# Depthwise convolution of the conformer mixer: taps redistributed over VectorE, GpSimd and TensorE, PSUM accumulators for the VectorE taps, and diagonal matrices built ahead of the first FFN

A Trainium2 kernel in Tile, reviewed for correctness before it was run.

## The reference

~~~python
import jax, jax.numpy as jnp
from jax import lax
import numpy as np
D_MODEL = 1024
BATCH = 1
SEQ = 256
DEPTH = 2
CHUNK = 64
N_MIXERS = 2
N_CONV_LAYERS = (DEPTH + 1) // 2
N_MLA_LAYERS = DEPTH // 2
D_FF = 2816
FFN_RES_WEIGHT = 0.5
CONV_WIDTH = 31
N_HEADS = 8
QK_NOPE = 128
QK_ROPE = 64
V_HEAD = 128
Q_LORA = 512
KV_LORA = 256
ROPE_THETA = 10000.0
Q_BLOCK = 128
RMS_EPS = 1e-6
POS_OFFSET_MAX = 65536
kernel_name = "hybrid_conformer_conv_mla_macaron"
def rmsnorm(x, g):
    xf = x.astype(jnp.float32)
    y = xf * lax.rsqrt(jnp.mean(xf * xf, axis=-1, keepdims=True) + RMS_EPS) * g.astype(jnp.float32)
    return y.astype(x.dtype)
def swiglu_ffn(h, w1, w3, w2):
    return (jax.nn.silu(h @ w1) * (h @ w3)) @ w2
def conv_module(h, w_pw1, w_dw, g_norm, w_pw2):
    u = h @ w_pw1
    a, b = jnp.split(u, 2, axis=-1)
    u = a * jax.nn.sigmoid(b)
    u = lax.conv_general_dilated(
        u, w_dw[:, None, :].astype(u.dtype), window_strides=(1,),
        padding=[(CONV_WIDTH - 1, 0)],
        dimension_numbers=("NWC", "WIO", "NWC"),
        feature_group_count=D_MODEL)
    u = jax.nn.silu(rmsnorm(u, g_norm))
    return u @ w_pw2
def apply_rope(x, cos, sin):
    half = x.shape[-1] // 2
    xf = x.astype(jnp.float32)
    x1, x2 = xf[..., :half], xf[..., half:]
    out = jnp.concatenate([x1 * cos - x2 * sin, x2 * cos + x1 * sin], axis=-1)
    return out.astype(x.dtype)
def mla(h, positions, w_a, g_q, g_kv, w_uq, w_ukv, w_o):
    a = h @ w_a
    c_q = rmsnorm(a[..., :Q_LORA], g_q)
    c_kv = rmsnorm(a[..., Q_LORA:Q_LORA + KV_LORA], g_kv)
    k_rope = a[..., Q_LORA + KV_LORA:]
    q = jnp.einsum("bsc,chd->bshd", c_q, w_uq)
    q_nope, q_rope = q[..., :QK_NOPE], q[..., QK_NOPE:]
    kv = jnp.einsum("bsc,chd->bshd", c_kv, w_ukv)
    k_nope, v = kv[..., :QK_NOPE], kv[..., QK_NOPE:]
    inv_freq = ROPE_THETA ** (-2.0 * jnp.arange(QK_ROPE // 2, dtype=jnp.float32) / QK_ROPE)
    ang = positions.astype(jnp.float32)[..., None] * inv_freq
    cos, sin = jnp.cos(ang), jnp.sin(ang)
    q_rope = apply_rope(q_rope, cos[:, :, None, :], sin[:, :, None, :])
    k_rope = apply_rope(k_rope, cos, sin)
    seq = h.shape[1]
    scale = (QK_NOPE + QK_ROPE) ** -0.5
    chunk_id = jnp.arange(seq) // CHUNK
    outs = []
    for blk in range(seq // Q_BLOCK):
        q0, q1 = blk * Q_BLOCK, (blk + 1) * Q_BLOCK
        s = (jnp.einsum("bqhd,bkhd->bhqk", q_nope[:, q0:q1], k_nope[:, :q1],
                        preferred_element_type=jnp.float32)
             + jnp.einsum("bqhr,bkr->bhqk", q_rope[:, q0:q1], k_rope[:, :q1],
                          preferred_element_type=jnp.float32)) * scale
        mask = chunk_id[q0:q1, None] >= chunk_id[None, :q1]
        s = jnp.where(mask[None, None], s, -jnp.inf)
        p = jax.nn.softmax(s, axis=-1).astype(v.dtype)
        outs.append(jnp.einsum("bhqk,bkhd->bqhd", p, v[:, :q1]))
    o = jnp.concatenate(outs, axis=1)
    return o.reshape(o.shape[0], seq, N_HEADS * V_HEAD) @ w_o
def setup_inputs(seed: int = 0) -> dict:
    key = jax.random.key(seed)
    ks = jax.random.split(key, 24)
    f32 = jnp.float32
    def w(k, shape, fan_in):
        return jax.random.normal(k, shape, f32) * (fan_in ** -0.5)
    def gain(k, shape):
        return 1.0 + 0.02 * jax.random.normal(k, shape, f32)
    x = jax.random.normal(ks[0], (BATCH, SEQ, D_MODEL), f32)
    offset = jax.random.randint(ks[1], (BATCH, 1), 0, POS_OFFSET_MAX, dtype=jnp.int32)
    positions = offset + jnp.arange(SEQ, dtype=jnp.int32)[None, :]
    return {
        "x": x,
        "positions": positions,
        "ffn_norm1": gain(ks[2], (DEPTH, D_MODEL)),
        "ffn1_w1": w(ks[3], (DEPTH, D_MODEL, D_FF), D_MODEL),
        "ffn1_w3": w(ks[4], (DEPTH, D_MODEL, D_FF), D_MODEL),
        "ffn1_w2": w(ks[5], (DEPTH, D_FF, D_MODEL), D_FF),
        "mix_norm": gain(ks[6], (DEPTH, D_MODEL)),
        "ffn_norm2": gain(ks[7], (DEPTH, D_MODEL)),
        "ffn2_w1": w(ks[8], (DEPTH, D_MODEL, D_FF), D_MODEL),
        "ffn2_w3": w(ks[9], (DEPTH, D_MODEL, D_FF), D_MODEL),
        "ffn2_w2": w(ks[10], (DEPTH, D_FF, D_MODEL), D_FF),
        "conv_w_pw1": w(ks[11], (N_CONV_LAYERS, D_MODEL, 2 * D_MODEL), D_MODEL),
        "conv_w_dw": w(ks[12], (N_CONV_LAYERS, CONV_WIDTH, D_MODEL), CONV_WIDTH),
        "conv_norm": gain(ks[13], (N_CONV_LAYERS, D_MODEL)),
        "conv_w_pw2": w(ks[14], (N_CONV_LAYERS, D_MODEL, D_MODEL), D_MODEL),
        "mla_w_a": w(ks[15], (N_MLA_LAYERS, D_MODEL, Q_LORA + KV_LORA + QK_ROPE), D_MODEL),
        "mla_q_norm": gain(ks[16], (N_MLA_LAYERS, Q_LORA)),
        "mla_kv_norm": gain(ks[17], (N_MLA_LAYERS, KV_LORA)),
        "mla_w_uq": w(ks[18], (N_MLA_LAYERS, Q_LORA, N_HEADS, QK_NOPE + QK_ROPE), Q_LORA),
        "mla_w_ukv": w(ks[19], (N_MLA_LAYERS, KV_LORA, N_HEADS, QK_NOPE + V_HEAD), KV_LORA),
        "mla_w_o": w(ks[20], (N_MLA_LAYERS, N_HEADS * V_HEAD, D_MODEL), N_HEADS * V_HEAD),
        "final_norm": gain(ks[21], (D_MODEL,)),
    }
def reference(x, positions, ffn_norm1, ffn1_w1, ffn1_w3, ffn1_w2, mix_norm, ffn_norm2,
              ffn2_w1, ffn2_w3, ffn2_w2, conv_w_pw1, conv_w_dw, conv_norm, conv_w_pw2,
              mla_w_a, mla_q_norm, mla_kv_norm, mla_w_uq, mla_w_ukv, mla_w_o, final_norm):
    h = x
    for i in range(DEPTH):
        h = h + FFN_RES_WEIGHT * swiglu_ffn(rmsnorm(h, ffn_norm1[i]), ffn1_w1[i], ffn1_w3[i], ffn1_w2[i])
        m = rmsnorm(h, mix_norm[i])
        j = i // N_MIXERS
        if i % N_MIXERS == 0:
            h = h + conv_module(m, conv_w_pw1[j], conv_w_dw[j], conv_norm[j], conv_w_pw2[j])
        else:
            h = h + mla(m, positions, mla_w_a[j], mla_q_norm[j], mla_kv_norm[j],
                        mla_w_uq[j], mla_w_ukv[j], mla_w_o[j])
        h = h + FFN_RES_WEIGHT * swiglu_ffn(rmsnorm(h, ffn_norm2[i]), ffn2_w1[i], ffn2_w3[i], ffn2_w2[i])
    return rmsnorm(h, final_norm)
_drawn_inputs = setup_inputs
def setup_inputs(seed=0):
    import zlib
    import numpy as np
    out = dict(_drawn_inputs(seed))
    spreads = {}
    factors = {'ffn_norm1': 4.755,
     'mix_norm': 4.206,
     'ffn_norm2': 5.764,
     'conv_norm': 3.963,
     'mla_q_norm': 8.0,
     'mla_kv_norm': 8.0,
     'final_norm': 2.762}
    for name, (base, spread) in spreads.items():
        noise = np.random.default_rng([zlib.crc32(name.encode()), seed]).standard_normal(out[name].shape)
        drawn = base * np.exp(spread * noise) if base else spread * noise
        out[name] = __import__('jax').numpy.asarray(drawn.astype(out[name].dtype))
    for name, factor in factors.items():
        out[name] = (out[name] * factor).astype(out[name].dtype)
    return out
~~~

## The kernel before

This version passed the check below.

~~~python
import math
from contextlib import ExitStack
import numpy as np
import concourse.bass as bass
import concourse.tile as tile
from concourse import mybir
from concourse.masks import make_identity
from concourse._compat import with_exitstack
F32 = mybir.dt.float32
F32R = mybir.dt.float32r
BF16 = mybir.dt.bfloat16
I32 = mybir.dt.int32
AF = mybir.ActivationFunctionType
ALU = mybir.AluOpType
AX = mybir.AxisListType
P = 128
D = 1024
S = 256
NT = S // P
KT = D // P
DFF = 2816
NF = DFF // P
HB = 2048
CHUNK = 64
TAPS = 31
PAD = TAPS - 1
H = 8
NOPE = 128
ROPE = 64
VH = 128
QL = 512
KVL = 256
THETA = 10000.0
EPS = 1e-6
RAW_BUFS = 3
W_BUFS = 4
WARM = 20
WARM_MS = 8
WARM_Z = 10
PIECES = 2
BEHIND = 6
CONV_CHUNKS = ((0, 1), (2, 3), (4, 5), (6, 7))
CONV_POOL = (((0, 17, 31),), ((2, 0, 31), (3, 0, 31)))
CONV_DVE = (((0, 0, 17), (1, 0, 31)), ((4, 0, 31), (7, 7, 31)))
CONV_PE = ((5, 0, 31), (7, 0, 7), (6, 0, 31))
CONV_ORDER = (1, 0, 5, 4, 7, 6, 2, 3)
SCALE = float((NOPE + ROPE) ** -0.5)
GCOL = {}
_n = 0
for _name, _w in (("ffn1_0", 8), ("ffn1_1", 8), ("mix_0", 8), ("mix_1", 8), ("ffn2_0", 8),
                  ("ffn2_1", 8), ("conv", 8), ("q", 4), ("kv", 2)):
    GCOL[_name] = _n
    _n += _w
NG = _n
def _parts(x, n, bits):
    out = []
    for _ in range(n):
        e = math.frexp(x)[1] - bits
        p = math.floor(x * 2.0 ** -e) * 2.0 ** e
        out.append(p)
        x -= p
    return out + [x]
@with_exitstack
def trunk(ctx: ExitStack, tc: tile.TileContext, x, pos, invf, gains, gfin, wdw,
          f1w13, f1w2, f2w13, f2w2, cw1, cw2, wa, wuq, wukv, wo, out):
    nc = tc.nc
    const = ctx.enter_context(tc.tile_pool(name="const", bufs=1))
    rawp = ctx.enter_context(tc.tile_pool(name="raw", bufs=RAW_BUFS))
    wp = ctx.enter_context(tc.tile_pool(name="w", bufs=W_BUFS))
    xp = ctx.enter_context(tc.tile_pool(name="x", bufs=1))
    tmp = ctx.enter_context(tc.tile_pool(name="tmp", bufs=2))
    small = ctx.enter_context(tc.tile_pool(name="small", bufs=4))
    ps = ctx.enter_context(tc.tile_pool(name="ps", bufs=1, space=bass.MemoryType.PSUM))
    n_uid = [0]
    def uid(s):
        n_uid[0] += 1
        return f"{s}_{n_uid[0]}"
    BANKS = {"A": 4, "B": 3, "C": 1}
    def bank(tag, name):
        return ps.tile([P, 512], F32, tag=tag, name=uid(name), bufs=BANKS[tag])
    blocks = []
    for i in range(2):
        for w13, w2 in ((f1w13, f1w2), (f2w13, f2w2)):
            for cc_ in range(6):
                for m in range(2):
                    blocks += [w13[i, m, 2 * cc_ + a_] for a_ in range(2 if cc_ < 5 else 1)]
            blocks += [w2[i, a_] for a_ in range(NF // 2)]
            if w13 is f1w13:
                if i == 0:
                    blocks += [cw1[a_] for a_ in range(8)] + [cw2[a_] for a_ in range(KT // 2)]
                else:
                    blocks += [wa[0], wa[1], wa[2][:, :1280], wa[3][:, :1280]]
                    blocks += [wuq[2], wuq[0], wukv[0], wukv[1], wuq[1]]
                    blocks += [wo[a_] for a_ in range(H // 2)]
    loaded = []
    n_used = [0]
    ahead_of = {}
    def order(ins, first):
        tc.add_manual_dep(ins.ins, first.name, mybir.DependencyInfo(
            mybir.DependencyClass.NoSync, mybir.DependencyReason.DATA), reason="order")
    def behind(ins):
        for first in ahead_of.get(ins.ins.engine, [])[-BEHIND:]:
            order(ins, first)
    def load(src, pieces=1, dmas=1):
        n = src.shape[-1]
        raw = rawp.tile([P, HB], F32, tag="raw", name=uid("raw"))
        hi = wp.tile([P, HB], F32R, tag="hi", name=uid("hi"))
        lo = wp.tile([P, HB], F32R, tag="lo", name=uid("lo"))
        if dmas == 1:
            nc.sync.dma_start(raw[:, :n], src)
        for i in range(pieces):
            c = slice(i * n // pieces, (i + 1) * n // pieces)
            if dmas > 1:
                nc.sync.dma_start(raw[:, c], src[:, c])
            behind(nc.scalar.copy(hi[:, c], raw[:, c]))
            behind(nc.vector.tensor_sub(lo[:, c], raw[:, c], hi[:, c].bitcast(F32)))
        return hi, lo
    def urgent(f):
        def g(*args, **kw):
            traced = nc.cur_bb.bb.instructions
            n = len(traced)
            with tc.high_priority():
                r = f(*args, **kw)
            last = {ins.engine: ins for ins in traced[n:]}
            for engine, ins in last.items():
                ahead_of.setdefault(engine, []).append(ins)
            return r
        return g
    def load_ahead(ahead=W_BUFS - 2):
        while len(loaded) < min(len(blocks), n_used[0] + ahead):
            loaded.append(load(blocks[len(loaded)], *((4, 4) if len(loaded) < 2 else (PIECES, 1))))
    def weights(n=1, more=True):
        out = []
        for _ in range(n):
            n_used[0] += 1
            if more:
                load_ahead()
            else:
                load_ahead(0)
            out.append(loaded[n_used[0] - 1])
        return out
    G = const.tile([P, NG], F32, name="G")
    nc.sync.dma_start(G, gains)
    h = [const.tile([P, D], F32, name=f"h{tb}") for tb in range(NT)]
    ident = const.tile([P, P], F32, name="ident")
    make_identity(nc, ident)
    neghalf = const.tile([P, 1], F32, name="neghalf")
    nc.gpsimd.memset(neghalf, -0.5)
    nc.scalar.activation(const.tile([P, 1], F32, name="silu"), neghalf, AF.Silu)
    still = const.tile([P, 256], BF16, name="still")
    nc.vector.memset(still, 0.0)
    def keep_warm(n, tag="C", after=None):
        b = bank(tag, "warm")
        for _ in range(n):
            mm = nc.tensor.matmul(b[:, :256], still[:, :P], still, start=True, stop=True)
            if after is not None:
                order(mm, after.ins)
    keep_warm(WARM)
    def mm3(o, ah, al, bh, bl, start, stop):
        nc.tensor.matmul(o, ah, bl, start=start, stop=False)
        nc.tensor.matmul(o, ah, bh, start=False, stop=False)
        nc.tensor.matmul(o, al, bh, start=False, stop=stop)
    def tbs(tb):
        return slice(tb * P, (tb + 1) * P)
    def rstd(src, n, name, scale_in=1.0):
        nh = n // 2
        ss = small.tile([P, 2], F32, tag="ss", name=uid("ss"))
        for i in range(2):
            junk = tmp.tile([P, 512], F32, tag="s", name=uid("junk"))
            nc.scalar.activation(junk[:, :nh], src[:, i * nh:(i + 1) * nh], AF.Square, scale=scale_in,
                                 accum_out=ss[:, i:i + 1])
        ms = small.tile([P, 2], F32, tag="ms", name=uid("ms"))
        nc.gpsimd.tensor_tensor(ms[:, 0:1], ss[:, 0:1], ss[:, 1:2], op=ALU.add)
        nc.gpsimd.tensor_scalar(ms[:, 1:2], ms[:, 0:1], 1.0 / n, EPS, op0=ALU.mult, op1=ALU.add)
        r = small.tile([P, 1], F32, tag="r", name=uid(name))
        nc.gpsimd.tensor_tensor(r, ms[:, 1:2], neghalf, op=ALU.pow)
        return r
    def transposed(src, q, n):
        b = bank("B", "tp")
        for j in range(n):
            nc.tensor.transpose(b[:, j * P:(j + 1) * P], src[:, (q + j) * P:(q + j + 1) * P], ident)
        return b
    @urgent
    def split_rows(src, q, n, gcol, dh, dl, tb):
        b = transposed(src, q, n)
        for j in range(n):
            k = q + j
            g = G[:, gcol + k:gcol + k + 1]
            nc.scalar.activation(dh[:, k, tbs(tb)], b[:, j * P:(j + 1) * P], AF.Copy, scale=g)
        for j in range(n):
            k = q + j
            g = G[:, gcol + k:gcol + k + 1]
            nc.vector.scalar_tensor_tensor(dl[:, k, tbs(tb)], b[:, j * P:(j + 1) * P], g,
                                           dh[:, k, tbs(tb)].bitcast(F32), op0=ALU.mult, op1=ALU.subtract)
    class Norm:
        def __init__(self, gname, half=False):
            self.col = GCOL[gname]
            self.half = half
            self.whole = False
            self.xh = xp.tile([P, KT, S], F32R, tag="Xh", name=uid("Xh"))
            self.xl = xp.tile([P, KT, S], F32R, tag="Xl", name=uid("Xl"))
            self.r = [None] * NT
            self.rh = [None] * NT
        def part(self, tb, q):
            split_rows(h[tb], 4 * q, 4, self.col, self.xh, self.xl, tb)
        @urgent
        def rms(self, tb):
            self.r[tb] = rstd(h[tb], D, "R")
            if self.half:
                r = small.tile([P, 1], F32, tag="rh", name=uid("rh"))
                nc.gpsimd.tensor_scalar(r, self.r[tb], 0.5, None, op0=ALU.mult)
                self.rh[tb] = r
        def early(self, i):
            if i == 1:
                self.part(0, 0)
            elif i == 2:
                self.part(0, 1)
                self.rms(0)
            elif i == 3:
                self.part(1, 0)
        def late(self):
            if not self.whole:
                self.part(1, 1)
                self.rms(1)
    class Final:
        def __init__(self, act):
            self.act = act
            self.gf = act.tile([P, D], F32, tag="gf", name="gf")
            nc.sync.dma_start(self.gf, gfin.partition_broadcast(P))
        def rows(self, tb):
            r = rstd(h[tb], D, "R")
            y = []
            for d in range(2):
                c = slice(d * 512, d * 512 + 512)
                t = self.act.tile([P, 512], F32, tag="hg", name=uid("hg"), bufs=4)
                nc.vector.tensor_mul(t, h[tb][:, c], self.gf[:, c])
                y.append(t)
            for d in range(2):
                c = slice(d * 512, d * 512 + 512)
                if d == 0:
                    nc.vector.tensor_scalar(y[d], y[d], r, None, op0=ALU.mult)
                else:
                    nc.scalar.activation(y[d], y[d], AF.Copy, scale=r)
                (nc.sync, nc.scalar)[d].dma_start(out[tbs(tb), c], y[d])
        def early(self, i):
            if i >= 2:
                self.rows(i - 2)
    class Rows:
        def __init__(self, zh, zl, nk):
            self.zh, self.zl, self.nk = zh, zl, nk
            self.o = {(tb, d): bank("A", "o") for tb in range(NT) for d in range(2)}
        def mm(self, part, i, tb, d):
            hi, lo = part
            for j in range(2):
                f = 2 * i + j
                c = slice(j * D + d * 512, j * D + d * 512 + 512)
                mm3(self.o[tb, d], self.zh[:, f, tbs(tb)], self.zl[:, f, tbs(tb)], hi[:, c], lo[:, c],
                    f == 0, f == self.nk - 1)
        def block(self, i):
            part, = weights()
            for tb in range(NT):
                for d in range(2):
                    self.mm(part, i, tb, d)
        def finish(self, rh, make_next, act):
            nb = self.nk // 2
            parts = weights(2)
            @urgent
            def add(tb, d):
                c = slice(d * 512, d * 512 + 512)
                if rh is None:
                    nc.vector.tensor_add(h[tb][:, c], self.o[tb, d], h[tb][:, c])
                else:
                    nc.vector.scalar_tensor_tensor(h[tb][:, c], self.o[tb, d], rh[tb], h[tb][:, c],
                                                   op0=ALU.mult, op1=ALU.add)
            nxt = None
            for i, (tb, d) in enumerate((tb, d) for tb in range(NT) for d in range(2)):
                for a, part in enumerate(parts):
                    self.mm(part, nb - 2 + a, tb, d)
                c = slice(d * 512, d * 512 + 512)
                add(tb, d)
                if nxt is None:
                    nxt = make_next(act)
                nxt.early(i)
            return nxt
    def ffn(X, make_next):
        with tc.tile_pool(name=uid("ffn"), bufs=1) as act:
            return ffn_in(act, X, make_next)
    def ffn_in(act, X, make_next):
        Gh = act.tile([P, NF, S], F32R, tag="Gh", name=uid("Gh"))
        Gl = act.tile([P, NF, S], F32R, tag="Gl", name=uid("Gl"))
        pend = []
        def flush():
            for c, tb, w, g in pend:
                b = transposed(g, 0, w // P)
                f = slice(4 * c, 4 * c + w // P)
                bv = b[:, :w].rearrange("p (j t) -> p j t", t=P)
                nc.scalar.copy(Gh[:, f, tbs(tb)], bv)
                nc.vector.tensor_sub(Gl[:, f, tbs(tb)], bv, Gh[:, f, tbs(tb)].bitcast(F32))
            pend.clear()
        for c in range(6):
            w = 512 if c < 5 else 256
            kn = HB // w
            u = {}
            for m in range(2):
                parts = weights(KT // kn, X.whole or c > 0 or m > 0)
                for tb in range(NT):
                    u[m, tb] = bank("A", "u")
                order = [(k, tb) for k in range(KT) for tb in range(NT)]
                if not (X.whole and c == 0 and m == 0):
                    order.sort(key=lambda t: (t[0] // kn, t[1]))
                if not X.whole and c == 0 and m == 0:
                    order.sort(key=lambda t: t[1])
                for i, (k, tb) in enumerate(order):
                    hi, lo = parts[k // kn]
                    j = k % kn
                    mm3(u[m, tb][:, :w], X.xh[:, k, tbs(tb)], X.xl[:, k, tbs(tb)], hi[:, j * w:(j + 1) * w],
                        lo[:, j * w:(j + 1) * w], k == 0, k == KT - 1)
                    if c == 0 and m == 0 and i == KT - 1:
                        X.late()
                        load_ahead()
                    if m == 0 and i == kn - 1:
                        flush()
            for tb in range(NT):
                s = tmp.tile([P, 512], F32, tag="s", name=uid("s"))
                nc.scalar.activation(s[:, :w], u[0, tb][:, :w], AF.Silu, scale=X.r[tb])
                g = tmp.tile([P, 512], F32, tag="g", name=uid("g"))
                nc.vector.tensor_mul(g[:, :w], s[:, :w], u[1, tb][:, :w])
                pend.append((c, tb, w, g))
        o = Rows(Gh, Gl, NF)
        for i in range(NF // 2 - 2):
            o.block(i)
            if i == 0:
                flush()
        return o.finish(X.rh, make_next, act)
    def conv(X, make_next):
        with tc.tile_pool(name="conv", bufs=1) as act:
            return conv_in(act, X, make_next)
    def conv_in(act, X, make_next):
        dw = const.tile([P, KT, TAPS], F32, name="dw")
        nc.sync.dma_start(dw, wdw)
        ones = const.tile([P, P], F32, name="ones")
        nc.gpsimd.memset(ones, 1.0)
        V = act.tile([P, KT, PAD + S], F32, tag="V", name="V")
        nc.gpsimd.memset(V[:, :, :PAD], 0.0)
        Y = act.tile([P, KT, S], F32, tag="Y", name="Y")
        diag = {}
        nd = 0
        for k, j0, j1 in CONV_PE:
            n = j1 - j0
            diag[k] = act.tile([P, 32 if n == TAPS else n, P], F32, tag=f"diag{nd}", name=uid("diag"))
            nd += 1
        def diagonals(i):
            k, j0, j1 = CONV_PE[i]
            for j in range(j0, j1, 4):
                n = min(4, j1 - j)
                behind(nc.gpsimd.tensor_tensor(diag[k][:, j - j0:j - j0 + n, :],
                                               ident.unsqueeze(1).to_broadcast([P, n, P]),
                                               dw[:, k, j:j + n].unsqueeze(2).to_broadcast([P, n, P]), op=ALU.mult))
        pend = []
        def flush():
            for ks, tb, v in pend:
                n = len(ks)
                b = transposed(v, 0, n)
                nc.scalar.copy(V[:, ks[0]:ks[0] + n, PAD + tb * P:PAD + (tb + 1) * P],
                               b[:, :n * P].rearrange("p (j t) -> p j t", t=P))
            pend.clear()
        @urgent
        def glu(u, n, tb):
            sg = tmp.tile([P, 512], F32, tag="s", name=uid("sg"))
            nc.scalar.activation(sg[:, :n], u[:, n:2 * n], AF.Sigmoid, scale=X.r[tb])
            v = tmp.tile([P, 512], F32, tag="g", name=uid("v"))
            nc.vector.scalar_tensor_tensor(v[:, :n], u[:, :n], X.r[tb], sg[:, :n], op0=ALU.mult, op1=ALU.mult)
            return v
        for i, ks in enumerate(CONV_CHUNKS):
            n = len(ks) * P
            w = 2 * n
            kn = HB // w
            parts = weights(len(ks), i > 0)
            u = [bank("A", "u") for _ in range(NT)]
            for tb in range(NT):
                for k in range(KT):
                    hi, lo = parts[k // kn]
                    j = k % kn
                    mm3(u[tb][:, :w], X.xh[:, k, tbs(tb)], X.xl[:, k, tbs(tb)], hi[:, j * w:(j + 1) * w],
                        lo[:, j * w:(j + 1) * w], k == 0, k == KT - 1)
                if tb == 0:
                    flush()
                    if i == 0:
                        X.late()
                        load_ahead()
                        for d in range(len(CONV_PE)):
                            diagonals(d)
                pend.append((ks, tb, glu(u[tb], n, tb)))
        flush()
        part = {}
        def in_turns(group):
            return sorted((((j - j0) / (j1 - j0), k, j, j == j0) for k, j0, j1 in group for j in range(j0, j1)))
        def taps_dve(group):
            for _, k, j, first in in_turns(group):
                v, w = V[:, k, j:j + S], dw[:, k, j:j + 1]
                if first:
                    nc.vector.tensor_scalar(Y[:, k, :], v, w, None, op0=ALU.mult)
                else:
                    nc.vector.scalar_tensor_tensor(Y[:, k, :], v, w, Y[:, k, :], op0=ALU.mult, op1=ALU.add)
        def taps_pool(group):
            y = {}
            for k, j0, j1 in group:
                y[k] = Y[:, k, :]
                if j1 - j0 < TAPS:
                    y[k] = act.tile([P, S], F32, tag=f"part{k}", name=uid("part"))
                    part[k] = y[k]
            for _, k, j, first in in_turns(group):
                v, w = V[:, k, j:j + S], dw[:, k, j:j + 1]
                if first:
                    nc.scalar.activation(y[k], v, AF.Copy, scale=w)
                else:
                    p = act.tile([P, S], F32, tag="prod", name=uid("prod"), bufs=6)
                    nc.scalar.activation(p, v, AF.Copy, scale=w)
                    nc.gpsimd.tensor_tensor(y[k], y[k], p, op=ALU.add)
        def taps_pe(k, j0, j1):
            b = bank("A", "y")
            for j in range(j0, j1):
                nc.tensor.matmul(b[:, :S], diag[k][:, j - j0, :], V[:, k, j:j + S], start=(j == j0),
                                 stop=(j == j1 - 1))
            if j1 - j0 < TAPS:
                part[k] = b[:, :S]
            else:
                nc.scalar.copy(Y[:, k, :], b[:, :S])
        load_ahead(W_BUFS)
        for item in CONV_PE[:-1]:
            taps_pe(*item)
        for group in CONV_POOL:
            taps_pool(group)
        for group in CONV_DVE:
            taps_dve(group)
        for k, p in part.items():
            nc.vector.tensor_add(Y[:, k, :], Y[:, k, :], p)
        msb = [bank(t, "ms") for t in "CB"]
        for i, k in enumerate(CONV_ORDER):
            if k == CONV_PE[-1][0]:
                taps_pe(*CONV_PE[-1])
            sq = act.tile([P, S], F32, tag="sq", name=uid("sq"), bufs=2)
            nc.scalar.activation(sq, Y[:, k, :], AF.Square)
            for tb in range(NT):
                last = nc.tensor.matmul(msb[tb][:, :1], sq[:, tbs(tb)], ones[:, :1], start=(i == 0),
                                        stop=(i == KT - 1))
        nc.scalar.activation(small.tile([P, 1], F32, tag="silu", name="silu2"), sq[:, :1], AF.Silu)
        keep_warm(WARM_MS, "A", last)
        ms = small.tile([P, NT], F32, tag="msc", name="msc")
        for tb in range(NT):
            nc.vector.tensor_scalar(ms[:, tb:tb + 1], msb[tb][:, :1], 1.0 / D, EPS, op0=ALU.mult, op1=ALU.add)
        rc = small.tile([P, NT], F32, tag="rc", name="rc")
        nc.gpsimd.tensor_tensor(rc, ms, neghalf.to_broadcast([P, NT]), op=ALU.pow)
        rb = bank("C", "rb")
        for tb in range(NT):
            dg = act.tile([P, P], F32, tag="dg", name=uid("dg"), bufs=2)
            nc.vector.tensor_scalar(dg, ident, rc[:, tb:tb + 1], None, op0=ALU.mult)
            last = nc.tensor.matmul(rb[:, tbs(tb)], ones, dg, start=True, stop=True)
        keep_warm(WARM_Z, "A", last)
        Z = act.tile([P, 2 * KT, S], F32R, tag="diag0", name="Z")
        Zh, Zl = Z[:, :KT, :], Z[:, KT:, :]
        for k in range(KT):
            z = act.tile([P, S], F32, tag="prod", name=uid("z"), bufs=6)
            nc.vector.tensor_mul(z, Y[:, k, :], rb[:, :S])
            g = G[:, GCOL["conv"] + k:GCOL["conv"] + k + 1]
            nc.scalar.activation(Zh[:, k, :], z, AF.Silu, scale=g)
            z2 = act.tile([P, S], F32, tag="prod", name=uid("z2"), bufs=6)
            nc.scalar.activation(z2, z, AF.Silu, scale=g)
            nc.vector.tensor_sub(Zl[:, k, :], z2, Zh[:, k, :].bitcast(F32))
        o = Rows(Zh, Zl, KT)
        for i in range(KT // 2 - 2):
            o.block(i)
        return o.finish(None, make_next, act)
    def rope_tables():
        pi = const.tile([P, NT], I32, name="pi")
        nc.sync.dma_start(pi, pos)
        fr = const.tile([P, 32], F32, name="fr")
        nc.sync.dma_start(fr, invf)
        pf = const.tile([P, NT], F32, name="pf")
        nc.vector.tensor_copy(pf, pi)
        ang = const.tile([P, NT, 32], F32, name="ang")
        for tb in range(NT):
            nc.vector.tensor_scalar(ang[:, tb, :], fr, pf[:, tb:tb + 1], None, op0=ALU.mult)
        a = ang.rearrange("p t f -> p (t f)")
        shape = [P, NT * 32]
        magic = 1.5 * 2.0 ** 23
        k = const.tile(shape, F32, name="turns")
        nc.vector.tensor_scalar(k, a, 1.0 / (2 * math.pi), magic, op0=ALU.mult, op1=ALU.add)
        nc.vector.tensor_scalar(k, k, -magic, None, op0=ALU.add)
        kh = const.tile(shape, F32, name="turns_h")
        nc.vector.tensor_scalar(kh, k, 1.0 / 2048, magic, op0=ALU.mult, op1=ALU.add)
        nc.vector.tensor_scalar(kh, kh, -magic, 2048.0, op0=ALU.add, op1=ALU.mult)
        kl = const.tile(shape, F32, name="turns_l")
        nc.vector.tensor_sub(kl, k, kh)
        r = const.tile(shape, F32, name="red")
        nc.vector.tensor_copy(r, a)
        for p in _parts(2 * math.pi, 3, 12):
            for kk in (kh, kl):
                nc.vector.scalar_tensor_tensor(r, kk, -p, r, op0=ALU.mult, op1=ALU.add)
        lim = 3.1415925
        nc.vector.tensor_scalar(r, r, -lim, lim, op0=ALU.max, op1=ALU.min)
        ra = const.tile(shape, F32, name="red_abs")
        nc.vector.tensor_scalar(ra, r, -1.0, None, op0=ALU.mult)
        nc.vector.tensor_max(ra, ra, r)
        nc.vector.tensor_scalar(ra, ra, -1.0, math.pi / 2, op0=ALU.mult, op1=ALU.add)
        cc = const.tile([P, NT, 2, 32], F32, name="cc")
        sn = const.tile([P, NT, 2, 32], F32, name="sn")
        r3 = r.rearrange("p (t f) -> p t f", f=32)
        ra3 = ra.rearrange("p (t f) -> p t f", f=32)
        for i in range(2):
            nc.scalar.activation(cc[:, :, i, :], ra3, AF.Sin)
        nc.scalar.activation(sn[:, :, 0, :], r3, AF.Sin, scale=-1.0)
        nc.scalar.activation(sn[:, :, 1, :], r3, AF.Sin)
        return cc, sn
    def rope(dst, src, n, cc, sn, tb):
        w = n * 64
        t1 = tmp.tile([P, 512], F32, tag="s", name=uid("rp1"))
        t2 = tmp.tile([P, 512], F32, tag="g", name=uid("rp2"))
        a = t1[:, :w].rearrange("p (n i f) -> p n i f", i=2, f=32)
        b = t2[:, :w].rearrange("p (n i f) -> p n i f", i=2, f=32)
        full = [P, n, 2, 32]
        nc.vector.tensor_tensor(a, src, cc[:, tb, :, :].unsqueeze(1).to_broadcast(full), op=ALU.mult)
        for i in range(2):
            nc.vector.tensor_tensor(b[:, :, i, :], src[:, :, 1 - i, :],
                                    sn[:, tb, i, :].unsqueeze(1).to_broadcast([P, n, 32]), op=ALU.mult)
        nc.vector.tensor_add(dst, t1[:, :w], t2[:, :w])
    def mla(X, make_next, cc, sn):
        with tc.tile_pool(name="mla", bufs=1) as act:
            return mla_in(act, X, make_next, cc, sn)
    def mla_in(act, X, make_next, cc, sn):
        R = X.r
        CQ = act.tile([P, H, S], F32R, tag="CQ", name="CQ")
        CQh, CQl = CQ[:, :4, :], CQ[:, 4:, :]
        CKh = act.tile([P, 2, S], F32R, tag="CKh", name="CKh")
        CKl = act.tile([P, 2, S], F32R, tag="CKl", name="CKl")
        KR = act.tile([P, S], F32, tag="KR", name="KR")
        mq = const.tile([P, P], BF16, name="mq")
        nc.gpsimd.memset(mq, 0.0)
        nc.gpsimd.memset(mq[0:1, :CHUNK], 1.0)
        mk = const.tile([P, CHUNK], BF16, name="mk")
        nc.gpsimd.memset(mk, 0.0)
        nc.gpsimd.memset(mk[0:1, :], -1e30)
        def low(parts, w, tb):
            u = bank("A", "a")
            for a in range(2):
                hi, lo = parts[a]
                for j in range(4):
                    k = 4 * a + j
                    mm3(u[:, :w], X.xh[:, k, tbs(tb)], X.xl[:, k, tbs(tb)], hi[:, j * w:(j + 1) * w],
                        lo[:, j * w:(j + 1) * w], k == 0, k == KT - 1)
            return u
        @urgent
        def normed(u, n, tb):
            r2 = rstd(u[:, :n], n, "r2", scale_in=R[tb])
            rr = small.tile([P, 1], F32, tag="rr", name=uid("rr"))
            nc.gpsimd.tensor_tensor(rr, r2, R[tb], op=ALU.mult)
            cn = act.tile([P, n], F32, tag=f"cn{n}", name=uid("cn"), bufs=2)
            nc.vector.tensor_scalar(cn, u[:, :n], rr, None, op0=ALU.mult)
            return cn
        def key_rope(u, tb):
            kx = act.tile([P, 64], F32, tag="kx", name=uid("kx"), bufs=2)
            nc.vector.tensor_scalar(kx, u[:, KVL:KVL + ROPE], R[tb], None, op0=ALU.mult)
            kd = act.tile([P, 2, 64], F32, tag="kd", name=uid("kd"), bufs=2)
            for i in range(2):
                rope(kd[:, i, :], kx.rearrange("p (n i f) -> p n i f", n=1, i=2), 1, cc, sn, tb)
            return kd.rearrange("p i f -> p (i f)")
        parts = weights(2, False)
        cq, ck, kd = [], [], []
        for tb in range(NT):
            u = low(parts, QL, tb)
            if tb == 0:
                X.late()
                load_ahead()
            cq.append(normed(u, QL, tb))
        parts = weights(2)
        for tb in range(NT):
            u = low(parts, KVL + ROPE, tb)
            ck.append(normed(u, KVL, tb))
            kd.append(key_rope(u, tb))
            split_rows(cq[tb], 0, 4, GCOL["q"], CQh, CQl, tb)
        QR = act.tile([P, 4, S], F32, tag="QR", name="QR")
        KN = xp.tile([P, H, S], F32, tag="Xh", name="KN")
        QN = xp.tile([P, H, S], F32, tag="Xl", name="QN")
        VV = act.tile([P, NT, H * VH], F32, tag="VV", name="VV")
        def nope(part, dst, nk, ch, cl, width, h0, heads):
            hi, lo = part
            for i in range(heads[0], heads[1], 2):
                b = bank("A", "nope")
                for e in range(2):
                    for k in range(nk):
                        c = slice(k * width + (i + e) * P, k * width + (i + e + 1) * P)
                        mm3(b[:, e * S:(e + 1) * S], hi[:, c], lo[:, c], ch[:, k, :], cl[:, k, :],
                            k == 0, k == nk - 1)
                nc.scalar.copy(dst[:, h0 + i:h0 + i + 2, :], b.rearrange("p (e t) -> p e t", t=S))
        (hi, lo), = weights()
        qr = []
        for tb in range(NT):
            u = bank("A", "qr")
            for k in range(4):
                mm3(u, CQh[:, k, tbs(tb)], CQl[:, k, tbs(tb)], hi[:, k * 512:(k + 1) * 512],
                    lo[:, k * 512:(k + 1) * 512], k == 0, k == 3)
            if tb == 0:
                for t in range(NT):
                    split_rows(ck[t], 0, 2, GCOL["kv"], CKh, CKl, t)
            q = act.tile([P, 512], F32, tag="cn512", name=uid("qrope"), bufs=2)
            rope(q, u.rearrange("p (n i f) -> p n i f", i=2, f=32), H, cc, sn, tb)
            qr.append(q)
        part, = weights()
        nope(part, QN, 4, CQh, CQl, 512, 0, (0, 4))
        for t in range(NT):
            b = transposed(kd[t], 0, 1)
            nc.scalar.copy(KR[:, tbs(t)], b[:, :P])
        for tb in range(NT):
            b = transposed(qr[tb], 0, 4)
            nc.scalar.copy(QR[:, :, tbs(tb)], b.rearrange("p (j t) -> p j t", t=P))
        kpart, = weights()
        nope(kpart, KN, 2, CKh, CKl, D, 0, (0, H))
        (hi, lo), = weights()
        for tb in range(NT):
            for d in range(2):
                b = bank("A", "v")
                for k in range(2):
                    c = slice(k * D + d * 512, k * D + d * 512 + 512)
                    mm3(b, CKh[:, k, tbs(tb)], CKl[:, k, tbs(tb)], hi[:, c], lo[:, c], k == 0, k == 1)
                nc.scalar.copy(VV[:, tb, d * 512:(d + 1) * 512], b)
        Oh = act.tile([P, H, S], F32R, tag="Oh", name="Oh")
        Ol = act.tile([P, H, S], F32R, tag="CQ", name="Ol")
        def scores(hd):
            half = slice(64 * (hd % 2), 64 * (hd % 2) + 64)
            b = bank("B", "sc")
            sc = {0: b[:, :P], 1: b[:, P:P + S]}
            for qb in range(NT):
                n = (qb + 1) * P
                nc.tensor.matmul(sc[qb], QN[:, hd, tbs(qb)], KN[:, hd, :n], start=True, stop=False)
                nc.tensor.matmul(sc[qb], QR[half, hd // 2, tbs(qb)], KR[half, :n], start=False, stop=False)
                nc.tensor.matmul(sc[qb][:, n - CHUNK:n], mq, mk, start=False, stop=True)
            return softmax(sc)
        @urgent
        def softmax(sc):
            nm = small.tile([P, NT], F32, tag="nm", name=uid("nm"))
            sm = small.tile([P, NT], F32, tag="sm", name=uid("sm"))
            pr = act.tile([P, 3 * P], F32, tag="pr", name=uid("pr"), bufs=3)
            pn = {0: pr[:, :P], 1: pr[:, P:]}
            for qb in range(NT):
                nc.vector.reduce_max(nm[:, qb:qb + 1], sc[qb], axis=AX.X)
            nc.vector.tensor_scalar(nm, nm, -SCALE, None, op0=ALU.mult)
            for qb in range(NT):
                nc.scalar.activation(pn[qb], sc[qb], AF.Exp, scale=SCALE, bias=nm[:, qb:qb + 1],
                                     accum_out=sm[:, qb:qb + 1])
            nc.vector.reciprocal(sm, sm)
            for qb in range(NT):
                nc.vector.tensor_scalar(pn[qb], pn[qb], sm[:, qb:qb + 1], None, op0=ALU.mult)
            return pr
        def probs(pr):
            b = transposed(pr, 0, 3)
            pt = act.tile([P, 3 * P], F32, tag="ptT", name=uid("ptT"), bufs=2)
            nc.scalar.copy(pt, b[:, :3 * P])
            return pt
        def values(hd, pt):
            b = bank("C", "pv")
            nc.tensor.matmul(b[:, :S], VV[:, 0, hd * VH:(hd + 1) * VH], pt[:, :S], start=True, stop=False)
            nc.tensor.matmul(b[:, P:S], VV[:, 1, hd * VH:(hd + 1) * VH], pt[:, S:], start=False, stop=True)
            nc.scalar.copy(Oh[:, hd, :], b[:, :S])
            nc.vector.tensor_sub(Ol[:, hd, :], b[:, :S], Oh[:, hd, :].bitcast(F32))
        pr, pt = {}, {}
        pr[0] = scores(0)
        part, = weights()
        nope(part, QN, 4, CQh, CQl, 512, 4, (0, 2))
        pr[1] = scores(1)
        nope(part, QN, 4, CQh, CQl, 512, 4, (2, 4))
        o = Rows(Oh, Ol, H)
        for i in range(2, H + 3):
            if i < H:
                pr[i] = scores(i)
            if i - 2 < H:
                pt[i - 2] = probs(pr[i - 2])
            if i - 3 in pt:
                values(i - 3, pt[i - 3])
            if i in (6, 8):
                o.block((i - 6) // 2)
        return o.finish(None, make_next, act)
    X = Norm("ffn1_0", half=True)
    for q in range(2):
        for tb in range(NT):
            c = slice(q * 512, q * 512 + 512)
            nc.sync.dma_start(h[tb][:, c], x[tbs(tb), c])
            X.part(tb, q)
        ahead_of.clear()
        load_ahead(q + 1)
    for tb in range(NT):
        X.rms(tb)
    ahead_of.clear()
    X.whole = True
    X = ffn(X, lambda act: Norm("mix_0"))
    X = conv(X, lambda act: Norm("ffn2_0", half=True))
    X = ffn(X, lambda act: Norm("ffn1_1", half=True))
    X = ffn(X, lambda act: Norm("mix_1"))
    cc, sn = rope_tables()
    X = mla(X, lambda act: Norm("ffn2_1", half=True), cc, sn)
    ffn(X, Final)
def _layout(x, positions, ffn_norm1, ffn1_w1, ffn1_w3, ffn1_w2, mix_norm, ffn_norm2,
            ffn2_w1, ffn2_w3, ffn2_w2, conv_w_pw1, conv_w_dw, conv_norm, conv_w_pw2,
            mla_w_a, mla_q_norm, mla_kv_norm, mla_w_uq, mla_w_ukv, mla_w_o, final_norm):
    c = np.ascontiguousarray
    def cols(w, width):
        k, n = w.shape
        return c(w.reshape(k // P, P, n // width, width).transpose(2, 1, 0, 3)).reshape(n // width, P, -1)
    def up(w):
        a = cols(w[:, :2560], 512).reshape(5, P, 2, HB).transpose(0, 2, 1, 3).reshape(10, P, HB)
        b = cols(w[:, 2560:], 256)
        return np.concatenate([a, b])
    def rows(w):
        k, n = w.shape
        return c(w.reshape(k // (2 * P), 2, P, n).transpose(0, 2, 1, 3)).reshape(k // (2 * P), P, 2 * n)
    def halves(w):
        k, n = w.shape
        return c(w.reshape(2, k // (2 * P), P, n).transpose(0, 2, 1, 3)).reshape(2, P, -1)
    g = lambda v: v.reshape(-1, P).T
    gains = c(np.concatenate([g(ffn_norm1[0]), g(ffn_norm1[1]), g(mix_norm[0]), g(mix_norm[1]),
                              g(ffn_norm2[0]), g(ffn_norm2[1]), g(conv_norm[0]), g(mla_q_norm[0]),
                              g(mla_kv_norm[0])], axis=1))
    cw1 = []
    for ks in CONV_CHUNKS:
        n = len(ks)
        w = conv_w_pw1[0].reshape(KT, P, 2, KT, P)[:, :, :, ks[0]:ks[0] + n, :]
        cw1.append(w.reshape(n, KT // n, P, 2 * n * P).transpose(0, 2, 1, 3).reshape(n, P, HB))
    wa = mla_w_a[0]
    waq = halves(wa[:, :QL])
    wak = halves(wa[:, QL:])
    wak = np.concatenate([wak, np.zeros((2, P, HB - wak.shape[2]), wak.dtype)], axis=2)
    uq = mla_w_uq[0]
    uqn = cols(c(uq[:, :, :NOPE]).reshape(QL, H * NOPE), 512)
    uqr = cols(c(uq[:, :, NOPE:]).reshape(QL, H * ROPE), 512)
    ukv = mla_w_ukv[0]
    ukv2 = [cols(c(ukv[:, :, s]).reshape(KVL, D), D) for s in (slice(0, NOPE), slice(NOPE, None))]
    invf = (THETA ** (-2.0 * np.arange(ROPE // 2) / ROPE)).astype(np.float32)
    return {
        "x": c(x[0]),
        "pos": c(positions[0].reshape(NT, P).T),
        "invf": c(np.broadcast_to(invf, (P, ROPE // 2))),
        "gains": gains,
        "gfin": c(final_norm),
        "wdw": c(conv_w_dw[0].reshape(TAPS, KT, P).transpose(2, 1, 0)),
        "f1w13": np.stack([np.stack([up(ffn1_w1[i]), up(ffn1_w3[i])]) for i in range(2)]),
        "f1w2": np.stack([rows(ffn1_w2[i]) for i in range(2)]),
        "f2w13": np.stack([np.stack([up(ffn2_w1[i]), up(ffn2_w3[i])]) for i in range(2)]),
        "f2w2": np.stack([rows(ffn2_w2[i]) for i in range(2)]),
        "cw1": np.concatenate(cw1),
        "cw2": rows(conv_w_pw2[0]),
        "wa": np.concatenate([waq, wak]),
        "wuq": np.concatenate([uqn, uqr]),
        "wukv": np.concatenate(ukv2),
        "wo": rows(mla_w_o[0]),
    }
def build(shapes):
    import concourse.bacc as _bacc
    nc = _bacc.Bacc("TRN2", target_bir_lowering=False, num_devices=1)
    args = [nc.dram_tensor(f"in_{n}", s, mybir.dt.from_np(np.dtype(d)), kind="ExternalInput").ap()
            for n, s, d in shapes]
    out = nc.dram_tensor("out", (S, D), F32, kind="ExternalOutput").ap()
    with tile.TileContext(nc, schedule_with_timeline_sim=True) as tc:
        trunk(tc, *args, out)
    return nc
def kernel(**inputs):
    from concourse.bass_utils import run_bass_kernel_spmd as _run
    arrays = _layout(**{k: np.asarray(v) for k, v in inputs.items()})
    nc = build([(n, a.shape, a.dtype) for n, a in arrays.items()])
    r = _run(nc, [{f"in_{n}": a for n, a in arrays.items()}], core_ids=[0])
    return r.results[0]["out"].reshape(1, S, D)
~~~

## The change

The change shortens the depthwise convolution by rebalancing its taps. The VectorE taps run as two alternating chains accumulated in PSUM banks, and the GpSimd and TensorE shares are redrawn. The diagonal weight matrices move to a pool of their own and are built during the first FFN, so that GpSimd has them ready when the convolution starts. Each gated block is transposed into `V` as an urgent step inside the next block's matmuls, and the last one is held back until the first taps have been issued.

~~~diff
--- before.py
+++ after.py
@@ -39,12 +39,12 @@
 WARM_Z = 10
 PIECES = 2
 BEHIND = 6
 CONV_CHUNKS = ((0, 1), (2, 3), (4, 5), (6, 7))
-CONV_POOL = (((0, 17, 31),), ((2, 0, 31), (3, 0, 31)))
-CONV_DVE = (((0, 0, 17), (1, 0, 31)), ((4, 0, 31), (7, 7, 31)))
-CONV_PE = ((5, 0, 31), (7, 0, 7), (6, 0, 31))
-CONV_ORDER = (1, 0, 5, 4, 7, 6, 2, 3)
+CONV_DVE = (((0, 0, 31), (2, 0, 31)), ((5, 0, 8), (7, 11, 31)))
+CONV_POOL = ((1, 0, 31), (3, 0, 31), (5, 8, 31))
+CONV_PE = ((4, 0, 31), (6, 0, 31), (7, 0, 11))
+CONV_ORDER = (0, 2, 1, 4, 3, 6, 5, 7)
 SCALE = float((NOPE + ROPE) ** -0.5)
 GCOL = {}
 _n = 0
 for _name, _w in (("ffn1_0", 8), ("ffn1_1", 8), ("mix_0", 8), ("mix_1", 8), ("ffn2_0", 8),
@@ -335,36 +335,21 @@
     def conv(X, make_next):
         with tc.tile_pool(name="conv", bufs=1) as act:
             return conv_in(act, X, make_next)
     def conv_in(act, X, make_next):
-        dw = const.tile([P, KT, TAPS], F32, name="dw")
-        nc.sync.dma_start(dw, wdw)
         ones = const.tile([P, P], F32, name="ones")
         nc.gpsimd.memset(ones, 1.0)
         V = act.tile([P, KT, PAD + S], F32, tag="V", name="V")
         nc.gpsimd.memset(V[:, :, :PAD], 0.0)
         Y = act.tile([P, KT, S], F32, tag="Y", name="Y")
-        diag = {}
-        nd = 0
-        for k, j0, j1 in CONV_PE:
-            n = j1 - j0
-            diag[k] = act.tile([P, 32 if n == TAPS else n, P], F32, tag=f"diag{nd}", name=uid("diag"))
-            nd += 1
-        def diagonals(i):
-            k, j0, j1 = CONV_PE[i]
-            for j in range(j0, j1, 4):
-                n = min(4, j1 - j)
-                behind(nc.gpsimd.tensor_tensor(diag[k][:, j - j0:j - j0 + n, :],
-                                               ident.unsqueeze(1).to_broadcast([P, n, P]),
-                                               dw[:, k, j:j + n].unsqueeze(2).to_broadcast([P, n, P]), op=ALU.mult))
         pend = []
+        @urgent
         def flush():
-            for ks, tb, v in pend:
-                n = len(ks)
-                b = transposed(v, 0, n)
-                nc.scalar.copy(V[:, ks[0]:ks[0] + n, PAD + tb * P:PAD + (tb + 1) * P],
-                               b[:, :n * P].rearrange("p (j t) -> p j t", t=P))
-            pend.clear()
+            ks, tb, v = pend.pop(0)
+            n = len(ks)
+            b = transposed(v, 0, n)
+            nc.scalar.copy(V[:, ks[0]:ks[0] + n, PAD + tb * P:PAD + (tb + 1) * P],
+                           b[:, :n * P].rearrange("p (j t) -> p j t", t=P))
         @urgent
         def glu(u, n, tb):
             sg = tmp.tile([P, 512], F32, tag="s", name=uid("sg"))
             nc.scalar.activation(sg[:, :n], u[:, n:2 * n], AF.Sigmoid, scale=X.r[tb])
@@ -382,64 +367,72 @@
                     hi, lo = parts[k // kn]
                     j = k % kn
                     mm3(u[tb][:, :w], X.xh[:, k, tbs(tb)], X.xl[:, k, tbs(tb)], hi[:, j * w:(j + 1) * w],
                         lo[:, j * w:(j + 1) * w], k == 0, k == KT - 1)
-                if tb == 0:
-                    flush()
-                    if i == 0:
-                        X.late()
-                        load_ahead()
-                        for d in range(len(CONV_PE)):
-                            diagonals(d)
+                    if k == 3 and pend:
+                        flush()
+                if i == 0 and tb == 0:
+                    X.late()
+                    load_ahead()
                 pend.append((ks, tb, glu(u[tb], n, tb)))
-        flush()
         part = {}
-        def in_turns(group):
-            return sorted((((j - j0) / (j1 - j0), k, j, j == j0) for k, j0, j1 in group for j in range(j0, j1)))
         def taps_dve(group):
-            for _, k, j, first in in_turns(group):
+            banks = [bank(t, "acc") for t in "CB"]
+            for i, (k, j0, j1) in enumerate(group):
+                c = slice(i * S, (i + 1) * S)
+                out = Y[:, k, :]
+                for j in range(j0, j1):
+                    v, w = V[:, k, j:j + S], dw[:, k, j:j + 1]
+                    acc = banks[(j - j0) % 2][:, c]
+                    if j - j0 < 2:
+                        nc.vector.tensor_scalar(acc, v, w, None, op0=ALU.mult)
+                    else:
+                        nc.vector.scalar_tensor_tensor(out if j == j1 - 1 else acc, v, w, acc,
+                                                       op0=ALU.mult, op1=ALU.add)
+                nc.vector.tensor_add(out, banks[(j1 - j0) % 2][:, c], out)
+        def taps_pool(k, j0, j1):
+            y = Y[:, k, :]
+            if j1 - j0 < TAPS:
+                y = act.tile([P, S], F32, name=uid("part"))
+                part[k] = y
+            for j in range(j0, j1):
                 v, w = V[:, k, j:j + S], dw[:, k, j:j + 1]
-                if first:
-                    nc.vector.tensor_scalar(Y[:, k, :], v, w, None, op0=ALU.mult)
-                else:
-                    nc.vector.scalar_tensor_tensor(Y[:, k, :], v, w, Y[:, k, :], op0=ALU.mult, op1=ALU.add)
-        def taps_pool(group):
-            y = {}
-            for k, j0, j1 in group:
-                y[k] = Y[:, k, :]
-                if j1 - j0 < TAPS:
-                    y[k] = act.tile([P, S], F32, tag=f"part{k}", name=uid("part"))
-                    part[k] = y[k]
-            for _, k, j, first in in_turns(group):
-                v, w = V[:, k, j:j + S], dw[:, k, j:j + 1]
-                if first:
-                    nc.scalar.activation(y[k], v, AF.Copy, scale=w)
+                if j == j0:
+                    nc.scalar.activation(y, v, AF.Copy, scale=w)
                 else:
                     p = act.tile([P, S], F32, tag="prod", name=uid("prod"), bufs=6)
                     nc.scalar.activation(p, v, AF.Copy, scale=w)
-                    nc.gpsimd.tensor_tensor(y[k], y[k], p, op=ALU.add)
+                    nc.gpsimd.tensor_tensor(y, y, p, op=ALU.add)
         def taps_pe(k, j0, j1):
             b = bank("A", "y")
             for j in range(j0, j1):
                 nc.tensor.matmul(b[:, :S], diag[k][:, j - j0, :], V[:, k, j:j + S], start=(j == j0),
                                  stop=(j == j1 - 1))
+            return b[:, :S]
+        def whole(k, j0, j1):
+            y = taps_pe(k, j0, j1)
             if j1 - j0 < TAPS:
-                part[k] = b[:, :S]
+                nc.vector.tensor_add(Y[:, k, :], y, Y[:, k, :])
             else:
-                nc.scalar.copy(Y[:, k, :], b[:, :S])
+                nc.scalar.copy(Y[:, k, :], y)
         load_ahead(W_BUFS)
-        for item in CONV_PE[:-1]:
-            taps_pe(*item)
-        for group in CONV_POOL:
-            taps_pool(group)
-        for group in CONV_DVE:
-            taps_dve(group)
+        while len(pend) > 1:
+            flush()
+        taps_dve(CONV_DVE[0])
+        for item in CONV_POOL:
+            taps_pool(*item)
+        whole(*CONV_PE[0])
+        flush()
+        taps_dve(CONV_DVE[1])
         for k, p in part.items():
-            nc.vector.tensor_add(Y[:, k, :], Y[:, k, :], p)
-        msb = [bank(t, "ms") for t in "CB"]
+            nc.vector.tensor_add(Y[:, k, :], p, Y[:, k, :])
+        msb = None
         for i, k in enumerate(CONV_ORDER):
-            if k == CONV_PE[-1][0]:
-                taps_pe(*CONV_PE[-1])
+            for item in CONV_PE[1:]:
+                if item[0] == k:
+                    whole(*item)
+            if msb is None:
+                msb = [bank(t, "ms") for t in "CB"]
             sq = act.tile([P, S], F32, tag="sq", name=uid("sq"), bufs=2)
             nc.scalar.activation(sq, Y[:, k, :], AF.Square)
             for tb in range(NT):
                 last = nc.tensor.matmul(msb[tb][:, :1], sq[:, tbs(tb)], ones[:, :1], start=(i == 0),
@@ -456,9 +449,9 @@
             dg = act.tile([P, P], F32, tag="dg", name=uid("dg"), bufs=2)
             nc.vector.tensor_scalar(dg, ident, rc[:, tb:tb + 1], None, op0=ALU.mult)
             last = nc.tensor.matmul(rb[:, tbs(tb)], ones, dg, start=True, stop=True)
         keep_warm(WARM_Z, "A", last)
-        Z = act.tile([P, 2 * KT, S], F32R, tag="diag0", name="Z")
+        Z = act.tile([P, 2 * KT, S], F32R, tag="Z", name="Z")
         Zh, Zl = Z[:, :KT, :], Z[:, KT:, :]
         for k in range(KT):
             z = act.tile([P, S], F32, tag="prod", name=uid("z"), bufs=6)
             nc.vector.tensor_mul(z, Y[:, k, :], rb[:, :S])
@@ -678,8 +671,21 @@
                 values(i - 3, pt[i - 3])
             if i in (6, 8):
                 o.block((i - 6) // 2)
         return o.finish(None, make_next, act)
+    dw = const.tile([P, KT, TAPS], F32, name="dw")
+    diag = {}
+    apart = ExitStack()
+    dpool = apart.enter_context(tc.tile_pool(name="diag", bufs=1))
+    def diagonals():
+        nc.sync.dma_start(dw, wdw)
+        for k, j0, j1 in CONV_PE:
+            diag[k] = dpool.tile([P, j1 - j0, P], F32, name=f"diag{k}")
+            for j in range(j0, j1, 4):
+                n = min(4, j1 - j)
+                nc.gpsimd.tensor_tensor(diag[k][:, j - j0:j - j0 + n, :],
+                                        ident.unsqueeze(1).to_broadcast([P, n, P]),
+                                        dw[:, k, j:j + n].unsqueeze(2).to_broadcast([P, n, P]), op=ALU.mult)
     X = Norm("ffn1_0", half=True)
     for q in range(2):
         for tb in range(NT):
             c = slice(q * 512, q * 512 + 512)
@@ -690,10 +696,12 @@
     for tb in range(NT):
         X.rms(tb)
     ahead_of.clear()
     X.whole = True
+    diagonals()
     X = ffn(X, lambda act: Norm("mix_0"))
     X = conv(X, lambda act: Norm("ffn2_0", half=True))
+    apart.close()
     X = ffn(X, lambda act: Norm("ffn1_1", half=True))
     X = ffn(X, lambda act: Norm("mix_1"))
     cc, sn = rope_tables()
     X = mla(X, lambda act: Norm("ffn2_1", half=True), cc, sn)
~~~

## The check

The check is the build for the chip, then a run in the instruction-level simulator with its race detector on. The run must end, and the outputs must be finite and agree with the reference within bounds. The ways it can end:

A. it passes
B. a data race: two accesses to the same memory (SBUF, PSUM or DRAM) that nothing orders, a PSUM bank conflict among them
C. a semaphore race: a wait that different increments can meet, or an increment or clear that is not ordered with a wait and can change what the wait sees
D. deadlock or hang: instructions wait on each other for ever, whether the build finds the cycle, the simulator stops, or the run times out
E. NaN or inf turns up in an output or on the way
F. wrong values: finite, but they differ from the reference by more than the check allows
G. a read of memory that was never written or still holds another tile's data, or an access out of bounds
H. the build refuses the kernel: no space, an operand or instruction that the hardware rules do not allow, or a check of the builder such as low-precision accumulation
I. the chip stops the program with an error

## The review, before the run

**SBUF space, the riskiest point.** `dpool` stays open across `ffn` and `conv`, so its bytes add to both. Bytes per partition, with 32-byte padding:
- `const` takes about 14,176, counting the rope tables and masks.
- `raw` takes 24,576, `w` 65,536, `x` 16,384, `tmp` 8,192 and `small` 1,280 (ten tags of four).
- These permanent pools sum to 130,144.
- `diag` takes (31 + 31 + 11)·512 = 37,376, giving 167,520.
- The first FFN adds `Gh` and `Gl`, 2·22,528, giving 212,576.
- `conv` adds V 9,152, Y 8,192, part 1,024, prod 6,144, sq 2,048, dg 1,024 and Z 16,384, giving 211,488.

The Trainium skill's SBUF page gives 224 KiB active less 16 KiB of descriptor scratch, or 212,992. The FFN peak leaves 416 bytes. A twelfth PE tap for row 7 would overflow, so 11 looks sized to the limit. A few small framework constants still fit. This place deserves the least trust.

**Pool nesting.** `apart` opens after every permanent pool, and `apart.close()` runs after the conv pool has closed. The nesting is therefore last-in, first-out. Later FFN tiles overlay diag and conv memory, and Tile's releases order that reuse.

**Flush order against tap reads.** One entry is appended per (chunk, tb), and one is popped at `k == 3` of the next. After the loop only chunk (6,7), tb 1 is pending, so the `while` loop does nothing. `taps_dve(CONV_DVE[0])` reads rows 0 and 2, the pool taps read 1, 3 and 5, and `whole(*CONV_PE[0])` reads 4. All of these are flushed by then. The final `flush()` precedes every use of rows 6 and 7.

**Tap coverage.** Rows 0 and 2 are on VectorE, 1 and 3 on GpSimd, 4 and 6 on PE. Row 5 is VectorE 0–8 plus pool 8–31. Row 7 is PE 0–11 plus VectorE 11–31. Each tap is counted once. `CONV_ORDER` is a permutation of 0..7, so the `start` and `stop` of `msb` hold.

**Two-chain parity.** With 31 taps the last index is 30, so bank 0's chain goes to `out` and `banks[31 % 2]` is the other chain. With 8 or 20 taps the last index is odd, bank 1's chain goes to `out`, and `banks[0]` is added. All are correct.

**PSUM operands.** Each `scalar_tensor_tensor` has one PSUM input (`acc`) and one SBUF input (`v`), with fp32 output. That meets the skill's PSUM rules on single PSUM inputs and 4-byte writes. Both rows of a group share a bank, but only VectorE touches it. Later matmuls there begin with `start=True`.

**Bank slots.** Tags A, B and C have 4, 3 and 1. In trace order C goes acc0, acc1, `msb[0]`, `rb`; each one's accessors precede the next first write. B goes acc0, last flush, acc1, `msb[1]`. For the fourth it is enough that acc0 is released, and acc0 finishes without any later tile. The A bank of `whole(7)` is released by a VectorE add whose `Y` input is already traced. No cycle was found.

**Manual ordering.** `behind` ties load copies only to urgent instructions traced earlier. The new urgent `flush` depends on earlier matmuls and weights, never on those loads. `load_ahead(W_BUFS)` reuses slots whose readers are already traced.

**Initialisation.** The diagonals fill every row with `n = min(4, j1 - j)`. The pad of `V` is memset. `Y[5]` and `Y[7]` are written by `taps_dve[1]` before the adds. `dw` and `diag` are closures assigned before `conv` is called, and the local `out` in `taps_dve` hides nothing needed there.

**Merging.** `part[5]` is written by ScalarE and GpSimd before its VectorE add, and Tile sees the tile dependency. `Z` has its own slot.

**Numerics.** Only the fp32 summation order and rounding change.

Chances: A 78, B 3, C 1, D 4, E 1, F 2, G 2, H 8, I 1.

Forecast: A

## The result

The version passed the check.

## An earlier try

An earlier version of this change deadlocked:

~~~text
DeadlockException: Deadlock detected!
Tile raw_429_2733 (needed by I-2736, InstDMACopy from kernel.py::110) is waiting for a slot of tag 'raw' of pool 'raw' (bufs=3); all of that tag's slots are held by raw_397_2546, raw_400_2554, raw_426_2725.
Tile hi_398_2547 (needed by I-2550, InstTensorCopy from kernel.py::115) is waiting for a slot of tag 'hi' of pool 'w' (bufs=4); all of that tag's slots are held by hi_250_1846, hi_253_1854, hi_264_1928, hi_267_1936.
Tile ms_360_2331 (needed by I-2335, InstMatmult from kernel.py::443) is waiting for a slot of tag 'C' of pool 'ps' (bufs=1); all of that tag's slots are held by acc_356_2296.
Tile part_358_2298 (needed by I-2306, InstTensorScalarPtr from kernel.py::392) is waiting for a slot of tag 'part5' of pool 'conv' (bufs=1); all of that tag's slots are held by part_331_2191.
Tile sq_364_2341 (needed by I-2342, InstActivation from kernel.py::441) is waiting for a slot of tag 'sq' of pool 'conv' (bufs=2); all of that tag's slots are held by sq_362_2333, sq_363_2337.
If the tiles on a line above must be live at the same time, raise bufs= for their tag or give some of them another tag.
[cut]
~~~

From that version to this one:

~~~diff
--- before.py
+++ after.py
@@ -380,9 +380,6 @@
             for i, (k, j0, j1) in enumerate(group):
                 c = slice(i * S, (i + 1) * S)
                 out = Y[:, k, :]
-                if j1 - j0 < TAPS:
-                    out = act.tile([P, S], F32, tag=f"part{k}", name=uid("part"))
-                    part.setdefault(k, []).append(out)
                 for j in range(j0, j1):
                     v, w = V[:, k, j:j + S], dw[:, k, j:j + 1]
                     acc = banks[(j - j0) % 2][:, c]
@@ -395,8 +392,8 @@
         def taps_pool(k, j0, j1):
             y = Y[:, k, :]
             if j1 - j0 < TAPS:
-                y = act.tile([P, S], F32, tag=f"part{k}", name=uid("part"))
-                part.setdefault(k, []).append(y)
+                y = act.tile([P, S], F32, name=uid("part"))
+                part[k] = y
             for j in range(j0, j1):
                 v, w = V[:, k, j:j + S], dw[:, k, j:j + 1]
                 if j == j0:
@@ -411,11 +408,10 @@
                 nc.tensor.matmul(b[:, :S], diag[k][:, j - j0, :], V[:, k, j:j + S], start=(j == j0),
                                  stop=(j == j1 - 1))
             return b[:, :S]
-        def whole(k, y):
-            if k in part:
-                for p in part[k]:
-                    nc.vector.tensor_add(Y[:, k, :], y, p)
-                    y = Y[:, k, :]
+        def whole(k, j0, j1):
+            y = taps_pe(k, j0, j1)
+            if j1 - j0 < TAPS:
+                nc.vector.tensor_add(Y[:, k, :], y, Y[:, k, :])
             else:
                 nc.scalar.copy(Y[:, k, :], y)
         load_ahead(W_BUFS)
@@ -424,17 +420,16 @@
         taps_dve(CONV_DVE[0])
         for item in CONV_POOL:
             taps_pool(*item)
-        whole(CONV_PE[0][0], taps_pe(*CONV_PE[0]))
+        whole(*CONV_PE[0])
         flush()
         taps_dve(CONV_DVE[1])
-        for k in sorted(set(part) - {k for k, _, _ in CONV_PE}):
-            nc.vector.tensor_add(Y[:, k, :], part[k][0], part[k][1])
-        last_y = {}
+        for k, p in part.items():
+            nc.vector.tensor_add(Y[:, k, :], p, Y[:, k, :])
         msb = None
         for i, k in enumerate(CONV_ORDER):
             for item in CONV_PE[1:]:
                 if item[0] == k:
-                    whole(k, taps_pe(*item))
+                    whole(*item)
             if msb is None:
                 msb = [bank(t, "ms") for t in "CB"]
             sq = act.tile([P, S], F32, tag="sq", name=uid("sq"), bufs=2)
~~~

## Which parts matter

Each of these was run through the same check:

- the change without its part at lines 339 to 366 (from `dw = const.tile([P, KT, TAPS], F32, name="dw")`) of the kernel before: was refused by the build ("ValueError: Not enough space for pool "conv" with 80.4375 kb per partition, max_allocated=0 in MemoryType.SB. There was 44.25 kb per partition left /   Pool allocated at kernel.py:336 /   line 790, in kernel: nc = build([(n, a.shape, a.dtype) for n, a in arrays.items()])")

## Why

The two places that decide the result are the SBUF budget and the partial sums of row 5. A run shown above speaks to each.

**Space.** The diagonals moved from the conv pool to `dpool`, which stays open across `ffn` and `conv`. The run without the part at lines 339 to 366 kept the old diagonals inside the conv pool as well, and the build refused it: `pool "conv" with 80.4375 kb per partition` against `44.25 kb per partition left`.
- 80.4375 KB is 82,368 bytes. The review's conv sum is 9,152 + 8,192 + 1,024 + 6,144 + 2,048 + 1,024 + 16,384 = 43,968. Two old diagonal tiles of 32·512 and one of 11·512 add 38,400, and 43,968 + 38,400 = 82,368.
- 44.25 KB is 45,312 bytes. The changed conv pool therefore fits with 1,344 bytes over.
- `Gh` and `Gl` need 45,056, so the first FFN fits with only 256 bytes over in that build. One more tap in `CONV_PE` costs 512 bytes and would not fit (not run).

**Partial sums of row 5.** Row 5 is split between GpSimd, `(5, 8, 31)`, and VectorE, `(5, 0, 8)`. The earlier try gave both partials the tag `part5` with one slot.
- In code order, `taps_pool` made the first, the holder `part_331_2191`.
- `taps_dve(CONV_DVE[1])` made the second, `part_358_2298`. Line 392, the `scalar_tensor_tensor` that writes the last tap of a chain, needed it.
- The holder's last reader was `nc.vector.tensor_add(Y[:, k, :], part[k][0], part[k][1])`. It comes after the waiter and needs the waiter's result, so the slot could never be freed.

Other lines of that report follow from this. `acc_356_2296` kept the only C bank, `ms_360_2331` waited for that bank, and `sq_364_2341` waited behind squares whose matmuls write `msb`. The route to the `raw` and `hi` lines is not spelled out in the lines shown; the report is cut.

Now VectorE writes `out = Y[:, k, :]`, which needs no further slot. Of row 5's two partials only the GpSimd one has an SBUF tile of its own, and only one pool item is shorter than `TAPS`. The merge `nc.vector.tensor_add(Y[:, k, :], p, Y[:, k, :])` follows both writers in code. Row 7 also goes straight to `Y`, and `whole` adds the PE bank to it.

**PSUM slots.** In the convolution, the one slot of tag C serves, in code order, the first `acc`, the second `acc`, `msb[0]` and `rb`. All uses of each come before the first write of the next. Moving the `bank` calls for `msb` alone would not change that, since a tile takes its slot at its first write. Starting the `msb` matmuls before `taps_dve(CONV_DVE[1])` would leave `msb[0]` holding the C bank while its later matmuls wait for rows 5 and 7, whose taps need that bank; that order was not run.

**Chains.** `banks[(j1 - j0) % 2]` is the chain that did not end in `out`: with 31 taps bank 1, with 8 or 20 taps bank 0. Choosing the other bank would add all but the last tap of one chain a second time and lose the other chain, a value error (not run).

**Flush.** Eight entries are appended and seven are popped at `k == 3`. Only rows 6 and 7 of the second token block are pending when the first taps are traced, and those taps read rows 0 to 5. The last `flush()` precedes every read of rows 6 and 7.

The evidence does not isolate the chains, the flush order or the urgent marking; for these only the whole version's pass is shown.

## On a chip

The pass does not show whether the new split is faster on a chip. The Trainium skill's VectorE page gives a larger fixed cost for PSUM-source than for SBUF-source VectorE instructions (120 against 58 cycles), and the VectorE taps now read their running sums from PSUM. Nothing shown measures this kernel on hardware.

## The review in hindsight

The forecast was right, and the place named as least trusted, the SBUF budget, is the one the left-out run shows to be tight. The conv sum of 211,488 less 167,520 is 43,968, which the refusal confirms to the byte.

One figure was off. The review said "The FFN peak leaves 416 bytes", while the refused build's 44.25 KB left implies 256, a difference of 160 bytes that nothing shown attributes to a particular buffer. "A few small framework constants still fit" covered that gap without counting it.

The deadlock search counted the slots of tags A, B and C but not that of the partial tile. "Merging" noted the order of the writers and that the dependency is tracked, which is right for this version; the earlier try, shown after the review, failed at that merge. In this version `out` stays `Y[:, k, :]` and `CONV_POOL` has a single short item, so no second partial tile competes for a slot. The review's tap-coverage paragraph listed those shares but did not draw this conclusion.

## What to carry to other kernels

When work on one row is split between engines, count the partial sums that one instruction must read together, and compare that with the slots of their tag: two different tiles of a one-slot tag that one add must read deadlock at build. Letting one engine write the final buffer directly removes the need for the second slot; check that the merging add is still ordered after both writers. When a buffer moves to a pool that stays open longer, add its bytes to every pool opened meanwhile and check that the old copy is gone.
